# A change to a kernel

A Trainium2 kernel in Tile. Each change is traced through the code before it is run; then its result is given, and at the end why.

## The inputs

From the reference program:

~~~python
D_MODEL = 1024
BATCH = 1
SEQ = 512
DEPTH = 2
N_MIXERS = 4
D_FF = 2816
EPS = 1e-6
S5_GROUP = 16
S5_GROUPS = D_MODEL // S5_GROUP
S5_STATE = 64
DT_MIN = 1e-3
DT_MAX = 1e-1
CONV_W = 31
GM_CHUNK = 128
GM_E = 2 * D_MODEL
GM_HEADS = 8
HEAD_DIM = 64
AT_HEADS = D_MODEL // HEAD_DIM
PATTERNS = ((128, 1), (512, 4), (2048, 16))
N_PATTERNS = len(PATTERNS)
BLOCK = 128
NUM_BUCKETS = 32
MAX_DISTANCE = 2048
kernel_name = "hybrid_interleaved_s5_conv_gmlp_dilated_attn"
~~~

The reference program's inputs, by name, type and shape:

~~~text
x: float32 [1, 512, 1024]
norm_pre: float32 [2, 3, 1024]
norm_post: float32 [2, 3, 1024]
ffn_w1: float32 [2, 2, 1024, 2816]
ffn_w3: float32 [2, 2, 1024, 2816]
ffn_w2: float32 [2, 2, 2816, 1024]
rel_bias: float32 [32, 48]
s5_w_in: float32 [1, 1024, 1024]
s5_a_re: float32 [1, 64, 64]
s5_a_im: float32 [1, 64, 64]
s5_log_dt: float32 [1, 64]
s5_b_re: float32 [1, 64, 64, 16]
s5_b_im: float32 [1, 64, 64, 16]
s5_c_re: float32 [1, 64, 16, 64]
s5_c_im: float32 [1, 64, 16, 64]
s5_d: float32 [1, 1024]
s5_w_glu: float32 [1, 1024, 1024]
s5_b_glu: float32 [1, 1024]
s5_w_out: float32 [1, 1024, 1024]
cv_w_in: float32 [1, 1024, 2048]
cv_b_in: float32 [1, 2048]
cv_dw: float32 [1, 31, 1024]
cv_dw_b: float32 [1, 1024]
cv_ln_g: float32 [1, 1024]
cv_ln_b: float32 [1, 1024]
cv_w_out: float32 [1, 1024, 1024]
cv_b_out: float32 [1, 1024]
gm_w_in: float32 [0, 1024, 4096]
gm_b_in: float32 [0, 4096]
gm_ln_g: float32 [0, 2048]
gm_ln_b: float32 [0, 2048]
gm_w_s: float32 [0, 8, 128, 128]
gm_b_s: float32 [0, 8, 128]
gm_w_out: float32 [0, 2048, 1024]
gm_b_out: float32 [0, 1024]
at_w_qkv: float32 [0, 1024, 9216]
at_w_out: float32 [0, 1024, 1024]
~~~

## The kernel

This version passes the check below. Parts that the changes do not touch are left out, as marked.

~~~python
from contextlib import ExitStack
import concourse.bass as bass
import concourse.tile as tile
from concourse import mybir
from concourse._compat import with_exitstack
F32 = mybir.dt.float32
F32R = mybir.dt.float32r
AF = mybir.ActivationFunctionType
ALU = mybir.AluOpType
P = 128
T = 512
NK = 8
NF = 22
EPS_SUM = 1024e-6
V_PRE, V_POST, V_BGLU, V_CBIN, V_DWB, V_LNG, V_LNB, V_CBOUT, V_DW = 0, 48, 96, 104, 120, 128, 136, 144, 152
CONV_W = 31
ND = 9
C_TAPS = (31, 0, 21, None, None, None, 20, 17)
NL = 2
S5_ORDER = "ptskwdcgol"
C_DIAG = (0, 6)
BUD_D = (6, 7, 7, 18, 20, 21)
BUD_G = (6, 7, 7, 12, 13, 13)
FFN_AHEAD = 3
PACE_D = (5,) * 20
PACE_E = (2,) * 20
# ... lines 27 to 29 left out
def trunk(ctx: ExitStack, tc: tile.TileContext, h, plan):
    nc = tc.nc
    PE, ACT, DVE, POOL = nc.tensor, nc.scalar, nc.vector, nc.gpsimd
    ctx.enter_context(tc.manual_schedule())
    cpool = ctx.enter_context(tc.tile_pool(name="cpool", bufs=1))
    pages = ctx.enter_context(tc.tile_pool(name="pages", bufs=39))
    rawp = ctx.enter_context(tc.tile_pool(name="rawp", bufs=3))
    statp = ctx.enter_context(tc.tile_pool(name="statp", bufs=2))
    tmpp = ctx.enter_context(tc.tile_pool(name="tmpp", bufs=5))
    psp = ctx.enter_context(tc.tile_pool(name="psp", bufs=8, space=bass.MemoryType.PSUM))
    count = [0]
    def nm(s):
        count[0] += 1
        return f"{s}{count[0]}"
    def page(dt=F32R):
        return pages.tile([P, 2, T], dt, tag="pg", name=nm("pg"))
    def flat(v):
        return v.rearrange("p a b -> p (a b)")
    def tmp():
        return tmpp.tile([P, T], F32, tag="tmp", name=nm("tmp"))
    def psum():
        return psp.tile([P, T], F32, tag="ps", name=nm("ps"))
    x = cpool.tile([P, NK, T], F32, name="x")
    vec = cpool.tile([P, h["vec"].shape[1]], F32, name="vec")
    gsc = cpool.tile([P, 96], F32, name="gsc")
    ones = cpool.tile([P, P], F32, name="ones")
    eps = cpool.tile([P, 1], F32, name="eps")
    lng = cpool.tile([P, 8], F32, name="lng")
    units = [h[name][i] for name, i in plan["units"]]
    NU = len(units)
# ... lines 60 to 62 left out
    def w_dma(n):
        while ptr["dma"] <= min(n, NU - 1):
            r = rawp.tile([P, 1024], F32, tag="raw", name=nm("raw"))
            nc.sync.dma_start(out=r, in_=units[ptr["dma"]])
            raws[ptr["dma"]] = r
            ptr["dma"] += 1
    def want(n):
        while ptr["split"] <= min(n, NU - 1):
            u = ptr["split"]
            w_dma(u)
            r = raws.pop(u)
            hi, lo = page(), page()
            hv, lv = hi.rearrange("p a b -> p (a b)"), lo.rearrange("p a b -> p (a b)")
            ACT.copy(hv, r)
            lo_engine[0].tensor_tensor(lv, r, hv.bitcast(F32), op=ALU.subtract)
            halves[u] = tuple(v.rearrange("p (k m) -> p k m", m=P) for v in (hv, lv))
            ptr["split"] += 1
            w_dma(u + 3)
    def mm3(out, u, s, xh, xl, start, stop):
        hi, lo = halves[u]
        PE.matmul(out, lhsT=hi[:, s, :], rhs=xh, start=start, stop=False)
        PE.matmul(out, lhsT=hi[:, s, :], rhs=xl, start=False, stop=False)
        PE.matmul(out, lhsT=lo[:, s, :], rhs=xh, start=False, stop=stop)
    def stat(acc):
        ps = psum()
        PE.matmul(ps[:, : acc.shape[1]], lhsT=ones, rhs=acc, start=True, stop=True)
        return ps[:, : acc.shape[1]]
    def rsqrt_steps(ps, y):
        n = y.shape[1]
        y0, u = tmp()[:, :n], tmp()[:, :n]
        ACT.activation(y0, ps, AF.Abs_reciprocal_sqrt, bias=eps)
        return [
            lambda: DVE.scalar_tensor_tensor(u, y0, -0.5, y0, op0=ALU.mult, op1=ALU.mult),
            lambda: DVE.scalar_tensor_tensor(u, ps, EPS_SUM, u, op0=ALU.add, op1=ALU.mult),
            lambda: DVE.scalar_tensor_tensor(y, u, 1.5, y0, op0=ALU.add, op1=ALU.mult),
        ]
    def rsqrt(ps, y):
        for f in rsqrt_steps(ps, y):
            f()
    def stat_tile():
        return statp.tile([P, T], F32, tag="acc", name=nm("acc"))
    def y_tile():
        return statp.tile([P, T], F32, tag="y", name=nm("y"))
    bg = {q: [] for q in "DEKTQP"}
    def pump(q, n=1):
        while n and bg[q]:
            if next(bg[q][0], StopIteration) is StopIteration:
                bg[q].pop(0)
            else:
                n -= 1
    def flush():
        while any(bg.values()):
            for q in "DEQKTP":
                pump(q)
    FULL = slice(0, T)
    HALVES = (slice(0, T // 2), slice(T // 2, T))
    def split_hi(k, cs, xn, pre, acc2):
        ACT.activation(xn[k][:, 0, cs], x[:, k, cs], AF.Copy, scale=gsc[:, pre + k : pre + k + 1])
        if k == 0:
            ACT.activation(acc2[:, cs], x[:, k, cs], AF.Square)
        else:
            sq = tmp()
            ACT.activation(sq[:, cs], x[:, k, cs], AF.Square)
            POOL.tensor_tensor(acc2[:, cs], acc2[:, cs], sq[:, cs], op=ALU.add)
    def split_lo(k, cs, xn, pre):
        g = gsc[:, pre + k : pre + k + 1]
        DVE.scalar_tensor_tensor(
            xn[k][:, 1, cs], x[:, k, cs], g, xn[k][:, 0, cs].bitcast(F32), op0=ALU.mult, op1=ALU.subtract
        )
    def entry_step(k, cs, xn, u0, ps4, outs=range(4)):
        for j in outs:
            mm3(ps4[j][:, cs], u0 + j, k, xn[k][:, 0, cs], xn[k][:, 1, cs], k == 0, k == NK - 1)
    def start(pre):
        xn = [page() for _ in range(NK)]
        acc2 = stat_tile()
        ps4 = [psum() for _ in range(4)]
# ... lines 139 to 149 left out
    def entry_norm(e):
        ps = stat(e["acc2"])
        e["y"] = y_tile()
        rsqrt(ps, e["y"])
    def proj(u0, nk, rhs, post, nl, pre, xn, bias=None, lead=None):
        acc, acc2 = stat_tile(), stat_tile()
        hp = [page(F32) for _ in range(4)]
        hs = [hp[m // 2][:, m % 2, :] for m in range(NK)]
        un = u0 + nk
        def unit(m, k):
            return u0 + (m * nk + k) // 8, (m * nk + k) % 8
        def product(m, k, ps, cs):
            u, s = unit(m, k)
            mm3(ps, u, s, rhs[k][:, 0, cs], rhs[k][:, 1, cs], k == 0, k == nk - 1)
        def evac(m, ps, cs):
            plus(square(m, ps, cs), cs)
        def square(m, ps, cs):
            sq = tmp() if m else acc
            ACT.activation(sq[:, cs], ps, AF.Square, bias=0.0 if bias is None else bias[:, m : m + 1])
            return sq
        def plus(sq, cs):
            if sq is not acc:
                DVE.tensor_tensor(acc[:, cs], acc[:, cs], sq[:, cs], op=ALU.add)
        def copy(m, ps, cs):
            if bias is None:
                DVE.tensor_copy(hs[m][:, cs], ps)
            else:
                DVE.tensor_scalar(hs[m][:, cs], ps, bias[:, m : m + 1], None, op0=ALU.add)
        if lead is not None:
            want(unit(3, nk - 1)[0])
            ps4 = [psum() for _ in range(4)]
            for s in range(2 * nk + 2):
                ck = lead(s)
                if ck:
                    for m in range(4):
                        product(m, ck[1], ps4[m][:, ck[0]], ck[0])
            want(unit(4, nk - 1)[0])
            for m in range(4):
                evac(m, ps4[m], FULL)
                copy(m, ps4[m], FULL)
        pend = None
# ... lines 191 to 209 left out
        last = range(NK - nl, NK)
        A, B = HALVES
# ... lines 212 to 236 left out
        pb = psb[NK - 1]
        todo = [(cs, k) for cs in HALVES for k in range(NK)]
        ps4 = [psum() for _ in range(4)] if pre is not None else None
        ts = {}
        def scaled(cs, k):
            ts[cs.start, k] = t = tmp()
            DVE.tensor_tensor(t[:, cs], hs[k][:, cs], y[:, cs], op=ALU.mult)
        def added(cs, k):
            t = ts.pop((cs.start, k))
            DVE.scalar_tensor_tensor(
                x[:, k, cs], t[:, cs], gsc[:, post + k : post + k + 1], x[:, k, cs], op0=ALU.mult, op1=ALU.add
            )
            if pre is not None:
                split_hi(k, cs, xn, pre, acc2)
            else:
                (nc.sync, nc.scalar)[k % 2].dma_start(out=h["out"][:, k, cs], in_=x[:, k, cs])
        side = []
# ... lines 254 to 276 left out
        return {"xn": xn, "ps": ps4, "acc2": acc2, "u": un} if pre is not None else None
    def ffn(e, post, pre, new_xn=None):
        u0, xn = e["u"], e["xn"]
        g = []
        def evac(m, pa, pb):
            y = e["y"]
            a, b = tmp(), tmp()
            DVE.tensor_tensor(a, pa, y, op=ALU.mult)
            ACT.activation(a, a, AF.Silu)
            DVE.tensor_tensor(b, pb, y, op=ALU.mult)
            DVE.tensor_tensor(a, a, b, op=ALU.mult)
            t = page()
            ACT.copy(t[:, 0, :], a)
            DVE.tensor_tensor(t[:, 1, :], a, t[:, 0, :].bitcast(F32), op=ALU.subtract)
            g.append(t)
        pend = None
# ... lines 293 to 321 left out
    if any(k == "s5" for k, _ in plan["subs"]):
        drp = ctx.enter_context(tc.tile_pool(name="drp", bufs=1, space=bass.MemoryType.DRAM))
        tab_d = drp.tile([8, P, 3584], F32, name="tab_d")
        f_d = drp.tile([256, P], F32, name="f_d")
        u_d = drp.tile([8, P, T], F32, name="u_d")
        y_d = drp.tile([8, P, T], F32, name="y_d")
        m4 = cpool.tile([P, 32], F32, name="m4")
    def s5_params(tb, F):
# ... lines 330 to 336 left out
        def new():
            return free.pop()
        def tt(a, b, op, o=None):
            o = new() if o is None else o
            DVE.tensor_tensor(o, a, b, op=op)
            return o
        def ts(a, c, op, c2=None, op2=None, o=None):
            o = new() if o is None else o
            if op2 is None:
                DVE.tensor_scalar(o, a, c, None, op0=op)
            else:
                DVE.tensor_scalar(o, a, c, c2, op0=op, op1=op2)
            return o
        def stt(a, c, b, op, op2, o=None):
            o = new() if o is None else o
            DVE.scalar_tensor_tensor(o, a, c, b, op0=op, op1=op2)
            return o
        M, A, S = ALU.mult, ALU.add, ALU.subtract
        MAGIC = 12582912.0
        def rnd(v):
            ts(v, MAGIC, A, o=v)
            return ts(v, MAGIC, S, o=v)
        def give(*vs):
            free.extend(vs)
# ... lines 361 to 413 left out
        def cmul(a, b, o):
            t1, t2 = tt(a[0], b[0], M), tt(a[1], b[1], M)
            t3, t4 = tt(a[0], b[1], M), tt(a[1], b[0], M)
            tt(t1, t2, S, o=o[0])
            tt(t3, t4, A, o=o[1])
            give(t1, t2, t3, t4)
            return o
# ... lines 421 to 424 left out
        tt(dt, ai, M, o=v)
        cs, sn = new(), new()
# ... lines 427 to 442 left out
        tt(mag, cs, M, o=a1[0])
        tt(mag, sn, M, o=a1[1])
# ... lines 445 to 449 left out
        tt(mag, mag, M, o=mag)
        tt(mag, mag, M, o=m4)
# ... lines 452 to 454 left out
        tt(den, t2, A, o=den)
        DVE.reciprocal(den, den)
        f = (new(), new())
        tt(nr, ar, M, o=f[0])
# ... lines 459 to 461 left out
        tt(nr, ai, M, o=t2)
# ... lines 463 to 474 left out
        def turned():
            pst = [psum() for _ in range(2)]
            for a in range(2):
                PE.transpose(pst[a][:, :P], F[:, a * P : a * P + P], ident)
            bg["T"].append(store(pst))
            yield
        def store(pst):
            ft = tmp()[:, :256].rearrange("p (a c) -> p a c", a=2)
            for a in range(2):
                DVE.tensor_copy(ft[:, a, :], pst[a][:, :P])
            nc.sync.dma_start(out=f_d.rearrange("(a r) c -> r a c", a=2), in_=ft)
            yield
        bg["K"].append(turned())
    def s5_turn(tb):
        H = page(F32).rearrange("p r (q c) -> p r q c", c=16)
# ... lines 490 to 501 left out
        for i in range(8):
            E = page(F32).rearrange("p r (q c) -> p r q c", q=4)
# ... lines 504 to 516 left out
    def s5_in():
        M, A, S = ALU.mult, ALU.add, ALU.subtract
        def load(i):
            bt, fb = page(F32), page(F32)
            nc.sync.dma_start(out=flat(bt), in_=h["s5b"][i, :, :1024])
            for t in range(4):
                src = f_d[t * 64 + i * 8 : t * 64 + i * 8 + 8, :].rearrange("r c -> (r c)")
                nc.sync.dma_start(out=flat(fb)[32 * t : 32 * t + 32, :], in_=src.partition_broadcast(32))
            return bt, fb
# ... lines 526 to 538 left out
    def s5_ops(tb, F):
        M, A, S = ALU.mult, ALU.add, ALU.subtract
        Fv = F.rearrange("p (t i r q) -> p t i r q", t=4, i=8, r=2)
        quads = lambda z: z.rearrange("p (q k g) -> p q k g", q=4, k=4)
        def load(i):
            cb = page(F32)
            nc.sync.dma_start(out=flat(cb)[:, :640], in_=h["s5b"][i, :, 1024:])
            return flat(cb)[:, :640].rearrange("p (n q g) -> p n q g", n=5, q=4)
# ... lines 547 to 558 left out
        def toeplitz(i, v, bx, ps):
            mm = bx[:, 0, :]
            DVE.memset(mm, 0.0)
            mv, pv = quads(mm), quads(ps)
            for t in range(4):
                s = slice(32 * t, 32 * t + 32)
                DVE.tensor_copy(mv[s, :, t:4, :], pv[s, :, 0 : 4 - t, :])
                DVE.tensor_tensor(mv[s, :, t, :], mv[s, :, t, :], v[s, 4], op=A)
            nc.sync.dma_start(out=tab_d[i, :, 3072:3584], in_=mm)
            yield
# ... lines 569 to 608 left out
        def params():
            p0, p1 = (flat(page(F32)) for _ in range(2))
            F, tb = p0[:, 640:896], {}
            for j, n in enumerate(("ar", "ai", "nar", "nai")):
                tb[n] = p0[:, 160 * j : 160 * j + 160].rearrange("p (q k) -> p q k", k=5)
            for j, n in enumerate(("er", "ei")):
                tb[n] = p1[:, 224 * j : 224 * j + 224].rearrange("p (j q) -> p j q", j=7)
            tb["turn"] = lambda: bg["E"].append(s5_turn(tb))
            yield from s5_params(tb, F)
            bg["Q"].append(s5_ops(tb, F))
            bg["P"].append(s5_in())
        bg["D"].append(params())
    def s5(e, post, pre):
        u0, xn = e["u"], e["xn"]
        M, A, D = ALU.mult, ALU.add, ALU.subtract
# ... lines 624 to 626 left out
        def load(i, parts):
            if not 0 <= i <= 7:
                return
            for a in parts:
                v = page(F32)
                w = 512 if a == 3 else 1024
                nc.sync.dma_start(out=flat(v)[:, :w], in_=tab_d[i, :, 1024 * a : 1024 * a + w])
                tabs.setdefault(i, {})[a] = v.rearrange("p r (q s) -> p r q s", q=4)
        def stacked(d):
            return d.rearrange("(t f) (q c) -> (f q) t c", t=4, q=4)
        def stack(i):
            if i <= 7:
                u = tmp()
                DVE.tensor_tensor(u, banks.pop(i), e["y"], op=M)
                nc.sync.dma_start(out=stacked(u_d[i]), in_=quad(u))
        def unstack(i):
            if i <= 7:
                nc.sync.dma_start(out=tabs[i][3][:, 1].rearrange("p q c -> p (q c)"), in_=u_d[i])
        def inputs(i):
            p, mu = tabs[i][0], tabs[i][3]
            wk[i] = [quad(psum()) for _ in range(2)]
            for r, b in enumerate(wk[i]):
                for j in range(4):
                    PE.matmul(b[:, j, :], lhsT=p[:, r, j, :], rhs=mu[:, 1, j, :], start=True, stop=True)
        def decay(i):
            if i <= 7:
                cf[i] = stat_tile()
                ACT.copy(quad(cf[i])[:, :, 1:], m4[:, 4 * i : 4 * i + 4].unsqueeze(2).to_broadcast([P, 4, n]))
                POOL.memset(quad(cf[i])[:, :, 0:1], 0.0)
        def turn(i):
            b0, b1 = wk[i]
            c, s = tabs[i][2][:, 0], tabs[i][2][:, 1]
            X, Y = (page(F32).rearrange("p r (q c) -> p r q c", q=4) for _ in range(2))
            DVE.tensor_tensor(X[:, 0], b0, c, op=M)
            DVE.tensor_tensor(Y[:, 0], b1, s, op=M)
            POOL.tensor_tensor(X[:, 0], X[:, 0], Y[:, 0], op=A)
            DVE.tensor_tensor(X[:, 1], b1, c, op=M)
            DVE.tensor_tensor(Y[:, 1], b0, s, op=M)
            POOL.tensor_tensor(X[:, 1], X[:, 1], Y[:, 1], op=D)
            wk[i] = X, Y
        def scan(i):
            X, Y = wk[i]
            f = cf.pop(i)
            for r in range(2):
                DVE.tensor_tensor_scan(
                    Y[:, r].rearrange("p q c -> p (q c)"), f, X[:, r].rearrange("p q c -> p (q c)"), 0.0, op0=M, op1=A
                )
        def back(i):
            X, Y = wk[i]
            c, s = (tabs[i][2][:, r, :, :n] for r in range(2))
            S = st[i] = page(F32).rearrange("p r (q c) -> p r q c", q=4)
            POOL.memset(S[:, :, :, 0:1], 0.0)
            DVE.tensor_tensor(S[:, 1, :, 1:], Y[:, 0, :, :n], s, op=M)
            POOL.tensor_tensor(X[:, 1, :, :n], Y[:, 1, :, :n], s, op=M)
            POOL.tensor_tensor(Y[:, 1, :, :n], Y[:, 1, :, :n], c, op=M)
            DVE.tensor_tensor(X[:, 0, :, :n], Y[:, 0, :, :n], c, op=M)
            POOL.tensor_tensor(S[:, 1, :, 1:], S[:, 1, :, 1:], Y[:, 1, :, :n], op=A)
        def state(i):
            X, Y = wk.pop(i)
            DVE.tensor_tensor(st[i][:, 0, :, 1:], X[:, 0, :, :n], X[:, 1, :, :n], op=D)
        def outputs(i):
            q, mu = tabs[i][1], tabs[i][3]
            del tabs[i]
            S = st.pop(i)
# ... lines 691 to 697 left out
        def gelu(i, ps):
            ys[i] = tmp()
            ACT.activation(ys[i], ps, AF.Gelu_apprx_tanh)
        def y_out(i):
            if i >= 0:
                nc.sync.dma_start(out=y_d[i], in_=ys.pop(i))
        def y_in(i):
            if i >= 0:
                if i % 2 == 0:
                    yf[i], yf[i + 1] = (lambda v: (v[:, 0, :], v[:, 1, :]))(page(F32))
                nc.sync.dma_start(out=quad(yf[i]), in_=stacked(y_d[i]))
        def parts(i):
            if i >= 0:
                t = yhl[i] = page()
                ACT.copy(t[:, 0, :], yf[i])
                DVE.tensor_tensor(t[:, 1, :], yf[i], t[:, 0, :].bitcast(F32), op=D)
        banks = {j: e["ps"][j] for j in range(4)}
        cf = {}
        def win(j, norm=False):
            want(u0 + j)
            banks[j] = psum()
            for k in range(NK):
                mm3(banks[j], u0 + j, k, xn[k][:, 0, :], xn[k][:, 1, :], k == 0, k == NK - 1)
                if norm and k == 4:
                    entry_norm(e)
        g0 = u0 + 8
        def glu_step(j0, bank, k):
            if k >= 0:
                for j in range(4):
                    mm3(bank[j], g0 + j0 + j, k, yhl[k][:, 0, :], yhl[k][:, 1, :], k == 0, k == NK - 1)
# ... lines 728 to 798 left out
        h4.extend(psum() for _ in range(4))
# ... lines 800 to 813 left out
    if any(k == "conv" for k, _ in plan["subs"]):
        drc = ctx.enter_context(tc.tile_pool(name="drc", bufs=1, space=bass.MemoryType.DRAM))
        z_d = drc.tile([8, P, T], F32, name="z_d")
        c_d = drc.tile([8, P, T], F32, name="c_d")
    def conv(e, post, pre):
        u0, xn = e["u"], e["xn"]
        M, A, S = ALU.mult, ALU.add, ALU.subtract
        nat = lambda v: v.rearrange("p (c t) -> p t c", t=4)
        per = lambda v: v.rearrange("p (t c) -> p t c", t=4)
        quad = lambda v: v.rearrange("p (q c) -> p q c", q=4)
        cp = [page(F32) for _ in range(4)]
        cs = [cp[i // 2][:, i % 2, :] for i in range(NK)]
        nk = stat_tile()
        zs, ops = {}, {}
        queue = {"D": [], "G": []}
        fin = []
        def dw(i, w):
            return vec[:, V_DW + 31 * i + w : V_DW + 31 * i + w + 1]
        def gate(i, pa, pb):
            y = e["y"]
            a, b = tmp(), tmp()
            DVE.tensor_tensor(b, pb, y, op=M)
            ACT.activation(b, b, AF.Sigmoid, bias=vec[:, V_CBIN + 8 + i : V_CBIN + 9 + i])
            DVE.tensor_tensor(a, pa, y, op=M)
            bi = vec[:, V_CBIN + i : V_CBIN + i + 1]
            if C_TAPS[i] is None:
                DVE.scalar_tensor_tensor(a, a, bi, b, op0=A, op1=M)
                nc.sync.dma_start(out=z_d[i], in_=a)
                z = pages.tile([P, 4, P + 8], F32, tag="pg", name=nm("pg"))
                DVE.memset(z[:, :, 0:8], 0.0)
                src = z_d[i].rearrange("(q f) (t c) -> t f q c", q=4, t=4)
                for t in range(4):
                    nc.sync.dma_start(out=z[32 * t : 32 * t + 32, :, 8:], in_=src[t])
                zs[i] = z
                return
            z = flat(page(F32))
            DVE.memset(z[:, 0:32], 0.0)
            DVE.scalar_tensor_tensor(nat(z[:, 32:544]), per(a), bi, per(b), op0=A, op1=M)
            n = C_TAPS[i]
            fp = flat(page(F32)) if n else None
            f = [fp[:, :T], fp[:, T:]] if n else None
            if n:
                queue["D"].append(taps_dve(i, z, n, f))
            m = C_DIAG[i - 6] if i >= 6 else 0
            if m:
                diags.append((i, z, n, m))
            if n < CONV_W:
                queue["G"].append(taps_pool(i, z, n, m, f))
        def total(i, a, b, eng):
            eng.tensor_tensor(per(cs[i]), nat(a), nat(b), op=A)
            fin.append(lambda: shifted(i))
        def taps_dve(i, z, n, acc):
            for w in range(n):
                v = z[:, 2 + w : 2 + w + T]
                a = acc[w % 2]
                if w == 0 and i == NK - 1:
                    DVE.scalar_tensor_tensor(nat(a), nat(v), dw(i, w), per(nk), op0=M, op1=A)
                elif w == 0:
                    DVE.tensor_scalar(a, v, dw(i, w), None, op0=M)
                elif w == 1:
                    DVE.tensor_scalar(a, v, dw(i, w), vec[:, V_DWB + i : V_DWB + i + 1], op0=M, op1=A)
                else:
                    DVE.scalar_tensor_tensor(a, v, dw(i, w), a, op0=M, op1=A)
                yield
            if n < CONV_W:
                DVE.tensor_tensor(acc[0], acc[0], acc[1], op=A)
            else:
                total(i, acc[0], acc[1], DVE)
            yield
        def diagonals():
            for i, z, n, m in diags:
                op = flat(page(F32))
                nc.sync.dma_start(out=op[:, : m * P], in_=h["diag"][i - 6, :, n * P : (n + m) * P])
                ps = psum()
                for j in range(m):
                    w = n + j
                    PE.matmul(
                        ps, lhsT=op[:, j * P : j * P + P], rhs=z[:, 2 + w : 2 + w + T], start=j == 0, stop=j == m - 1
                    )
                more[i] = ps
            diags.clear()
        diags, more = [], {}
        def taps_pool(i, z, n, m, part):
            bufs = [v[:, j, :] for v in [page(F32) for _ in range(3)] for j in range(2)]
            acc, free = bufs[0], bufs[1:]
            for w in range(n + m, CONV_W):
                v = z[:, 2 + w : 2 + w + T]
                if w == n + m:
                    b = vec[:, V_DWB + i : V_DWB + i + 1] if n == 0 else 0.0
                    ACT.activation(acc, v, AF.Identity, scale=dw(i, w), bias=b)
                else:
                    a = free[w % 5]
                    ACT.activation(a, v, AF.Copy, scale=dw(i, w))
                    if w < CONV_W - 1 or n:
                        POOL.tensor_tensor(acc, acc, a, op=A)
                    else:
                        total(i, acc, a, POOL)
                yield
            if n:
                fin.append(lambda: both(i, acc, part[0]))
        def both(i, a, b):
            if i in more:
                DVE.tensor_tensor(b, more[i], b, op=A)
            if i == NK - 1:
                ends.extend((a, b))
            else:
                total(i, a, b, DVE)
        def shifted(i):
            if i == 0:
                ps = psum()
                PE.matmul(ps, lhsT=ones, rhs=cs[0], start=True, stop=True)
                fin.append(lambda: shift(ps))
            fin.append(lambda: sums_of(i))
        def shift(ps):
            ACT.activation(nk, ps, AF.Copy, scale=-1.0 / P)
            have.append(0)
        have = []
        seen = []
        def sums_of(i):
            if not have:
                fin.append(lambda: sums_of(i))
                return
            if C_TAPS[i] is None:
                DVE.scalar_tensor_tensor(cs[i], cs[i], vec[:, V_DWB + i : V_DWB + i + 1], nk, op0=A, op1=A)
            else:
                DVE.tensor_tensor(cs[i], cs[i], nk, op=A)
            sq = tmp()
            ACT.activation(sq, cs[i], AF.Square)
            seen.append((cs[i], sq))
        def add_sums():
            if not ps12:
                ps12.extend(psum()[:, : T // 2] for _ in range(4))
            while seen:
                first = not added
                c, sq = seen.pop(0)
                for n, ps in enumerate(ps12):
                    PE.matmul(ps, lhsT=ones, rhs=(c, sq)[n % 2][:, HALVES[n // 2]], start=first, stop=False)
                added.append(0)
        ps12, added, ends = [], [], []
        def operators(i):
            t = C_TAPS[:i].count(None)
            op = []
            for a in range(5):
                v = flat(page(F32))
                n = min(1024, 4 * ND * P - 1024 * a)
                nc.sync.dma_start(out=v[:, :n], in_=h["toep"][t, :, 1024 * a : 1024 * a + n])
                op += [v[:, P * d : P * d + P] for d in range(n // P)]
            ops[i] = op
        def banded(i):
            z, op = zs.pop(i), ops.pop(i)
            ps = psum()
            for q in range(4):
                for d in range(ND):
                    PE.matmul(
                        ps[:, q * P : q * P + P],
                        lhsT=op[ND * q + d],
                        rhs=z[:, q, 8 - d : 8 - d + P],
                        start=d == 0,
                        stop=d == ND - 1,
                    )
            return i, ps
        def unstack(i, ps):
            c = page(F32)[:, 0, :]
            ACT.copy(c, ps)
            back.append((i, c))
        def fetch():
            while back:
                i, c = back.pop()
                dst = c_d[i].rearrange("(q f) (t c) -> t f q c", q=4, t=4)
                for t in range(4):
                    nc.sync.dma_start(out=dst[t], in_=quad(c[32 * t : 32 * t + 32, :]))
                nc.sync.dma_start(out=cs[i], in_=c_d[i])
                fin.append(lambda: shifted(i))
        def step(kind, n):
            while n and queue[kind]:
                if next(queue[kind][0], StopIteration) is StopIteration:
                    queue[kind].pop(0)
                else:
                    n -= 1
        def finish():
            now, fin[:] = list(fin), []
            for f in now:
                f()
        banks = [i for i in range(NK) if C_TAPS[i] is None]
        back, done = [], None
        pend = None
        want(u0 + 7)
        operators(banks[0])
        for i in range(2, NK):
            want(u0 + 2 * i + 1)
            pa, pb = psum(), psum()
            for j, ps in enumerate((pa, pb)):
                for k in range(NK):
                    mm3(ps, u0 + 2 * i + j, k, xn[k][:, 0, :], xn[k][:, 1, :], k == 0, k == NK - 1)
                    if i == 2 and j == 0 and k == 4:
                        entry_norm(e)
                if j == 0 and i - 2 in banks:
                    done = banded(i - 2)
            want(u0 + 2 * i + 3)
            if i == 2:
                ACT.preload_act_table(AF.Sigmoid)
                for n in range(2):
                    gate(n, e["ps"][2 * n], e["ps"][2 * n + 1])
            else:
                gate(*pend)
                fetch()
            pend = i, pa, pb
            finish()
            step("D", BUD_D[i - 2])
            step("G", BUD_G[i - 2])
            if i in banks and i > banks[0]:
                operators(i)
            if done:
                unstack(*done)
                done = None
        gate(*pend)
        fetch()
        diagonals()
        want(u0 + 16 + 3)
        while queue["D"] or queue["G"]:
            step("D", 2)
            step("G", 1)
            if len(added) < 5:
                finish()
                add_sums()
        while fin:
            finish()
            add_sums()
        ACT.preload_act_table(AF.Abs_reciprocal_sqrt)
        q, v, y0, w = tmp(), tmp(), tmp(), tmp()
        yp = page(F32)
        y, my = yp[:, 0, :], yp[:, 1, :]
        cz = cs[NK - 1]
        for n, c in enumerate(HALVES):
            t = slice(2 * n, 2 * n + 2)
            DVE.tensor_tensor(per(cz)[:, t], nat(ends[0])[:, t], nat(ends[1])[:, t], op=A)
            ACT.activation(w[:, c], cz[:, c], AF.Square)
            PE.matmul(ps12[2 * n], lhsT=ones, rhs=cz[:, c], start=False, stop=True)
            PE.matmul(ps12[2 * n + 1], lhsT=ones, rhs=w[:, c], start=False, stop=True)
        for n, c in enumerate(HALVES):
            ACT.activation(q[:, c], ps12[2 * n], AF.Square, scale=1.0 / 32)
            DVE.tensor_tensor(v[:, c], ps12[2 * n + 1], q[:, c], op=S)
            ACT.activation(y0[:, c], v[:, c], AF.Abs_reciprocal_sqrt, bias=eps)
        ACT.preload_act_table(AF.Silu)
        def newton(n):
            c = HALVES[n]
            return [
                lambda: DVE.scalar_tensor_tensor(w[:, c], y0[:, c], -0.5, y0[:, c], op0=M, op1=M),
                lambda: DVE.scalar_tensor_tensor(w[:, c], v[:, c], EPS_SUM, w[:, c], op0=A, op1=M),
                lambda: DVE.scalar_tensor_tensor(y[:, c], w[:, c], 1.5, y0[:, c], op0=A, op1=M),
                lambda: DVE.scalar_tensor_tensor(my[:, c], ps12[2 * n], 1.0 / 1024, y[:, c], op0=M, op1=M),
            ]
        for f in newton(0):
            f()
        side = newton(1)
        rhs = [page() for _ in range(NK)]
        todo = [(c, k) for c in HALVES for k in range(NK)]
        def lead(s):
            if s < len(todo):
                c, k = todo[s]
                DVE.tensor_tensor(cs[k][:, c], cs[k][:, c], y[:, c], op=M)
                if side:
                    side.pop(0)()
                DVE.tensor_tensor(cs[k][:, c], cs[k][:, c], my[:, c], op=S)
                ACT.activation(
                    cs[k][:, c], cs[k][:, c], AF.Silu, scale=lng[:, k : k + 1], bias=vec[:, V_LNB + k : V_LNB + k + 1]
                )
                ACT.copy(rhs[k][:, 0, c], cs[k][:, c])
            if s >= 2:
                c, k = todo[s - 2]
                DVE.tensor_tensor(rhs[k][:, 1, c], cs[k][:, c], rhs[k][:, 0, c].bitcast(F32), op=S)
                return c, k
        return proj(
            u0 + 16, NK, rhs, post, NL, pre, [page() for _ in range(NK)], bias=vec[:, V_CBOUT : V_CBOUT + 8], lead=lead
        )
    nc.scalar.dma_start(out=vec, in_=h["vec"])
    for k in range(NK):
        nc.sync.dma_start(out=x[:, k, :], in_=h["x"][:, k, :])
# ... lines 1092 to 1110 left out
        pre = subs[i + 1][1] * 8 if i + 1 < len(subs) else None
        post = 48 + idx * 8
# ... lines 1113 to 1122 left out
    def cols(v):
        return v.reshape(-1, P).T
    def square(w):
        return np.ascontiguousarray(w.reshape(-1, P, w.shape[1] // P, P).transpose(2, 1, 0, 3)).reshape(-1, P, 1024)
# ... lines 1127 to 1195 left out
SUBS = [("ffn", 0), ("s5", 1), ("ffn", 2), ("ffn", 3), ("conv", 4), ("ffn", 5)]
def kernel(**inputs):
# ... lines 1198 to 1202 left out
    h = {n: nc.dram_tensor(n, v.shape, mybir.dt.from_np(v.dtype), kind="ExternalInput").ap() for n, v in arrays.items()}
    h["out"] = nc.dram_tensor("out", (P, NK, T), F32, kind="ExternalOutput").ap()
# ... lines 1205 to 1210 left out
~~~

## The check

Each version is built for the chip and then run in the instruction-level simulator with its race detector on. The run must end, and the outputs must be finite and agree with the reference within bounds. A version can fail by a data race, a semaphore race, a deadlock, NaN or inf, wrong values, a read of memory that it has not written, or a refusal by the build. The simulator fills memory that was never written with NaN and refuses most reads of bytes that still belong to an earlier tile. Tile gives a tile its slot at its first write; tiles of one tag take their slots in the order in which the code first writes them, while other ready work may be reordered; a deadlock over slots is found when the kernel is built.

## Change 1, to the kernel above

~~~diff
--- before.py
+++ after.py
@@ -15,12 +15,13 @@
 V_PRE, V_POST, V_BGLU, V_CBIN, V_DWB, V_LNG, V_LNB, V_CBOUT, V_DW = 0, 48, 96, 104, 120, 128, 136, 144, 152
 CONV_W = 31
 ND = 9
-C_TAPS = (31, 0, 21, None, None, None, 20, 17)
+C_TAPS = (31, 0, 21, None, None, None, 0, 0)
 NL = 2
 S5_ORDER = "ptskwdcgol"
-C_DIAG = (0, 6)
-BUD_D = (6, 7, 7, 18, 20, 21)
-BUD_G = (6, 7, 7, 12, 13, 13)
+C_LAST = ((16, 3), (16, 3), (16, 3), (16, 3))
+BUD_D = (6, 7, 7, 18, 12, 12, 12, 12)
+BUD_G = (6, 7, 7, 12, 7, 7, 7, 7)
+BUD_T = (4, 3)
 FFN_AHEAD = 3
 PACE_D = (5,) * 20
 PACE_E = (2,) * 20
@@ -151,16 +152,16 @@
         ps = stat(e["acc2"])
         e["y"] = y_tile()
         rsqrt(ps, e["y"])
-    def proj(u0, nk, rhs, post, nl, pre, xn, bias=None, lead=None):
+    def proj(u0, nk, rhs, post, nl, pre, xn, bias=None, lead=None, part=None):
         acc, acc2 = stat_tile(), stat_tile()
         hp = [page(F32) for _ in range(4)]
         hs = [hp[m // 2][:, m % 2, :] for m in range(NK)]
         un = u0 + nk
         def unit(m, k):
             return u0 + (m * nk + k) // 8, (m * nk + k) % 8
-        def product(m, k, ps, cs):
+        def product(m, k, ps, cs, part=lambda v, cs: v[:, cs]):
             u, s = unit(m, k)
-            mm3(ps, u, s, rhs[k][:, 0, cs], rhs[k][:, 1, cs], k == 0, k == nk - 1)
+            mm3(ps, u, s, part(rhs[k][:, 0, :], cs), part(rhs[k][:, 1, :], cs), k == 0, k == nk - 1)
         def evac(m, ps, cs):
             plus(square(m, ps, cs), cs)
         def square(m, ps, cs):
@@ -182,7 +183,8 @@
                 ck = lead(s)
                 if ck:
                     for m in range(4):
-                        product(m, ck[1], ps4[m][:, ck[0]], ck[0])
+                        cut = part or (lambda v, cs: v[:, cs])
+                        product(m, ck[1], cut(ps4[m], ck[0]), ck[0], cut)
             want(unit(4, nk - 1)[0])
             for m in range(4):
                 evac(m, ps4[m], FULL)
@@ -818,25 +820,31 @@
     def conv(e, post, pre):
         u0, xn = e["u"], e["xn"]
         M, A, S = ALU.mult, ALU.add, ALU.subtract
+        ALL, EARLY, LATE = (0, T), (0, T // 2), (T // 2, T)
         nat = lambda v: v.rearrange("p (c t) -> p t c", t=4)
-        per = lambda v: v.rearrange("p (t c) -> p t c", t=4)
         quad = lambda v: v.rearrange("p (q c) -> p q c", q=4)
         cp = [page(F32) for _ in range(4)]
         cs = [cp[i // 2][:, i % 2, :] for i in range(NK)]
         nk = stat_tile()
-        zs, ops = {}, {}
+        zs, ops, fs, gs = {}, {}, {}, {}
         queue = {"D": [], "G": []}
-        fin = []
+        fin, have, seen, with_shift = [], [], [], set()
+        def per(v, seg):
+            return v.rearrange("p (t c) -> p t c", t=4)[:, :, seg[0] // 4 : seg[1] // 4]
         def dw(i, w):
             return vec[:, V_DW + 31 * i + w : V_DW + 31 * i + w + 1]
-        def gate(i, pa, pb):
+        def taps(i, seg):
+            return C_LAST[2 * (seg is LATE) + i - 6] if i >= 6 else (C_TAPS[i], 0)
+        def gate(i, pa, pb, seg):
             y = e["y"]
             a, b = tmp(), tmp()
-            DVE.tensor_tensor(b, pb, y, op=M)
-            ACT.activation(b, b, AF.Sigmoid, bias=vec[:, V_CBIN + 8 + i : V_CBIN + 9 + i])
-            DVE.tensor_tensor(a, pa, y, op=M)
+            pv = lambda v: per(v, seg)
+            DVE.tensor_tensor(pv(b), pv(pb), pv(y), op=M)
+            ACT.activation(pv(b), pv(b), AF.Sigmoid, bias=vec[:, V_CBIN + 8 + i : V_CBIN + 9 + i])
+            DVE.tensor_tensor(pv(a), pv(pa), pv(y), op=M)
             bi = vec[:, V_CBIN + i : V_CBIN + i + 1]
-            if C_TAPS[i] is None:
+            n, m = taps(i, seg)
+            if n is None:
                 DVE.scalar_tensor_tensor(a, a, bi, b, op0=A, op1=M)
                 nc.sync.dma_start(out=z_d[i], in_=a)
                 z = pages.tile([P, 4, P + 8], F32, tag="pg", name=nm("pg"))
@@ -846,28 +854,29 @@
                     nc.sync.dma_start(out=z[32 * t : 32 * t + 32, :, 8:], in_=src[t])
                 zs[i] = z
                 return
-            z = flat(page(F32))
-            DVE.memset(z[:, 0:32], 0.0)
-            DVE.scalar_tensor_tensor(nat(z[:, 32:544]), per(a), bi, per(b), op0=A, op1=M)
-            n = C_TAPS[i]
-            fp = flat(page(F32)) if n else None
-            f = [fp[:, :T], fp[:, T:]] if n else None
+            if i not in zs:
+                zs[i] = flat(page(F32))
+                DVE.memset(zs[i][:, 0:32], 0.0)
+            z = zs[i]
+            DVE.scalar_tensor_tensor(nat(z[:, 32 + seg[0] : 32 + seg[1]]), pv(a), bi, pv(b), op0=A, op1=M)
+            if n and i not in fs:
+                fp = flat(page(F32))
+                fs[i] = [fp[:, :T], fp[:, T:]]
             if n:
-                queue["D"].append(taps_dve(i, z, n, f))
-            m = C_DIAG[i - 6] if i >= 6 else 0
+                queue["D"].append(taps_dve(i, z, seg, n, n + m == CONV_W))
             if m:
-                diags.append((i, z, n, m))
-            if n < CONV_W:
-                queue["G"].append(taps_pool(i, z, n, m, f))
-        def total(i, a, b, eng):
-            eng.tensor_tensor(per(cs[i]), nat(a), nat(b), op=A)
-            fin.append(lambda: shifted(i))
-        def taps_dve(i, z, n, acc):
+                diags.append((i, z, seg, n, m))
+            if n + m < CONV_W:
+                queue["G"].append(taps_pool(i, z, seg, n, m))
+        def taps_dve(i, z, seg, n, alone):
+            lo, hi = seg
+            acc = [v[:, lo:hi] for v in fs[i]]
             for w in range(n):
-                v = z[:, 2 + w : 2 + w + T]
+                v = z[:, 2 + w + lo : 2 + w + hi]
                 a = acc[w % 2]
-                if w == 0 and i == NK - 1:
-                    DVE.scalar_tensor_tensor(nat(a), nat(v), dw(i, w), per(nk), op0=M, op1=A)
+                if w == 0 and have:
+                    DVE.scalar_tensor_tensor(nat(a), nat(v), dw(i, w), per(nk, seg), op0=M, op1=A)
+                    with_shift.add((i, seg))
                 elif w == 0:
                     DVE.tensor_scalar(a, v, dw(i, w), None, op0=M)
                 elif w == 1:
@@ -875,81 +884,89 @@
                 else:
                     DVE.scalar_tensor_tensor(a, v, dw(i, w), a, op0=M, op1=A)
                 yield
-            if n < CONV_W:
+            if not alone:
                 DVE.tensor_tensor(acc[0], acc[0], acc[1], op=A)
             else:
-                total(i, acc[0], acc[1], DVE)
+                both(i, seg, acc[0], acc[1])
             yield
         def diagonals():
-            for i, z, n, m in diags:
+            for i, z, seg, n, m in diags:
                 op = flat(page(F32))
                 nc.sync.dma_start(out=op[:, : m * P], in_=h["diag"][i - 6, :, n * P : (n + m) * P])
-                ps = psum()
+                lo, hi = seg
+                ps = psum()[:, : hi - lo]
                 for j in range(m):
-                    w = n + j
-                    PE.matmul(
-                        ps, lhsT=op[:, j * P : j * P + P], rhs=z[:, 2 + w : 2 + w + T], start=j == 0, stop=j == m - 1
-                    )
-                more[i] = ps
+                    v = z[:, 2 + n + j + lo : 2 + n + j + hi]
+                    PE.matmul(ps, lhsT=op[:, j * P : j * P + P], rhs=v, start=j == 0, stop=j == m - 1)
+                more[i, seg] = ps
             diags.clear()
         diags, more = [], {}
-        def taps_pool(i, z, n, m, part):
-            bufs = [v[:, j, :] for v in [page(F32) for _ in range(3)] for j in range(2)]
+        def taps_pool(i, z, seg, n, m):
+            lo, hi = seg
+            if i not in gs:
+                gs[i] = [v[:, j, :] for v in [page(F32) for _ in range(3)] for j in range(2)]
+            bufs = [v[:, lo:hi] for v in gs[i]]
             acc, free = bufs[0], bufs[1:]
             for w in range(n + m, CONV_W):
-                v = z[:, 2 + w : 2 + w + T]
+                v = z[:, 2 + w + lo : 2 + w + hi]
                 if w == n + m:
                     b = vec[:, V_DWB + i : V_DWB + i + 1] if n == 0 else 0.0
                     ACT.activation(acc, v, AF.Identity, scale=dw(i, w), bias=b)
                 else:
                     a = free[w % 5]
                     ACT.activation(a, v, AF.Copy, scale=dw(i, w))
-                    if w < CONV_W - 1 or n:
+                    if w < CONV_W - 1 or n or m:
                         POOL.tensor_tensor(acc, acc, a, op=A)
                     else:
-                        total(i, acc, a, POOL)
+                        total(i, seg, acc, a, POOL)
                 yield
             if n:
-                fin.append(lambda: both(i, acc, part[0]))
-        def both(i, a, b):
-            if i in more:
-                DVE.tensor_tensor(b, more[i], b, op=A)
-            if i == NK - 1:
-                ends.extend((a, b))
-            else:
-                total(i, a, b, DVE)
-        def shifted(i):
+                fin.append(lambda: both(i, seg, acc, fs[i][0][:, lo:hi]))
+            elif m:
+                fin.append(lambda: total(i, seg, more[i, seg], acc, DVE))
+        def both(i, seg, a, b):
+            if (i, seg) in more:
+                DVE.tensor_tensor(b, more[i, seg], b, op=A)
+            total(i, seg, a, b, DVE)
+        def total(i, seg, a, b, eng):
+            eng.tensor_tensor(per(cs[i], seg), nat(a), nat(b), op=A)
+            fin.append(lambda: shifted(i, seg))
+        def shifted(i, seg):
             if i == 0:
                 ps = psum()
                 PE.matmul(ps, lhsT=ones, rhs=cs[0], start=True, stop=True)
                 fin.append(lambda: shift(ps))
-            fin.append(lambda: sums_of(i))
+            fin.append(lambda: sums_of(i, seg))
         def shift(ps):
             ACT.activation(nk, ps, AF.Copy, scale=-1.0 / P)
             have.append(0)
-        have = []
-        seen = []
-        def sums_of(i):
+        def sums_of(i, seg):
             if not have:
-                fin.append(lambda: sums_of(i))
+                fin.append(lambda: sums_of(i, seg))
                 return
-            if C_TAPS[i] is None:
+            c = per(cs[i], seg)
+            if taps(i, seg)[0] is None:
                 DVE.scalar_tensor_tensor(cs[i], cs[i], vec[:, V_DWB + i : V_DWB + i + 1], nk, op0=A, op1=A)
-            else:
-                DVE.tensor_tensor(cs[i], cs[i], nk, op=A)
+            elif (i, seg) not in with_shift:
+                DVE.tensor_tensor(c, c, per(nk, seg), op=A)
             sq = tmp()
-            ACT.activation(sq, cs[i], AF.Square)
-            seen.append((cs[i], sq))
+            ACT.activation(per(sq, seg), c, AF.Square)
+            seen.append((seg, cs[i], sq))
         def add_sums():
-            if not ps12:
-                ps12.extend(psum()[:, : T // 2] for _ in range(4))
             while seen:
-                first = not added
-                c, sq = seen.pop(0)
-                for n, ps in enumerate(ps12):
-                    PE.matmul(ps, lhsT=ones, rhs=(c, sq)[n % 2][:, HALVES[n // 2]], start=first, stop=False)
-                added.append(0)
-        ps12, added, ends = [], [], []
+                seg, c, sq = seen.pop(0)
+                if seg not in sums:
+                    sums[seg], added[seg] = [psum() for _ in range(2)], 0
+                first, added[seg] = added[seg] == 0, added[seg] + 1
+                last = added[seg] == (6 if seg is ALL else 2)
+                for ps, v in zip(sums[seg], (c, sq)):
+                    PE.matmul(per(ps, seg), lhsT=ones, rhs=per(v, seg), start=first, stop=last)
+                if seg is ALL and last:
+                    sp = page(F32)
+                    for j in range(2):
+                        ACT.copy(sp[:, j, :], sums[seg][j])
+                        most.append(sp[:, j, :])
+        sums, added, most = {}, {}, []
         def operators(i):
             t = C_TAPS[:i].count(None)
             op = []
@@ -983,7 +1000,7 @@
                 for t in range(4):
                     nc.sync.dma_start(out=dst[t], in_=quad(c[32 * t : 32 * t + 32, :]))
                 nc.sync.dma_start(out=cs[i], in_=c_d[i])
-                fin.append(lambda: shifted(i))
+                fin.append(lambda: shifted(i, ALL))
         def step(kind, n):
             while n and queue[kind]:
                 if next(queue[kind][0], StopIteration) is StopIteration:
@@ -994,97 +1011,110 @@
             now, fin[:] = list(fin), []
             for f in now:
                 f()
+        def drain(d=2, g=1):
+            while queue["D"] or queue["G"]:
+                step("D", d)
+                step("G", g)
+            while fin:
+                finish()
+                if fin:
+                    add_sums()
         banks = [i for i in range(NK) if C_TAPS[i] is None]
         back, done = [], None
+        wins = [(i, ALL) for i in range(2, 6)] + [(i, half) for half in (EARLY, LATE) for i in (6, 7)]
         pend = None
         want(u0 + 7)
         operators(banks[0])
-        for i in range(2, NK):
-            want(u0 + 2 * i + 1)
+        for s, (i, seg) in enumerate(wins):
+            want(u0 + min(2 * i + 1, 15))
             pa, pb = psum(), psum()
             for j, ps in enumerate((pa, pb)):
                 for k in range(NK):
-                    mm3(ps, u0 + 2 * i + j, k, xn[k][:, 0, :], xn[k][:, 1, :], k == 0, k == NK - 1)
+                    o, xh, xl = ps, xn[k][:, 0, :], xn[k][:, 1, :]
+                    if seg is not ALL:
+                        o, xh, xl = (per(v, seg) for v in (o, xh, xl))
+                    mm3(o, u0 + 2 * i + j, k, xh, xl, k == 0, k == NK - 1)
                     if i == 2 and j == 0 and k == 4:
                         entry_norm(e)
-                if j == 0 and i - 2 in banks:
-                    done = banded(i - 2)
-            want(u0 + 2 * i + 3)
-            if i == 2:
+                if j == 0 and s in banks:
+                    done = banded(s)
+                if j == 0:
+                    add_sums()
+            want(u0 + min(2 * i + 3, 15))
+            if s == 0:
                 ACT.preload_act_table(AF.Sigmoid)
                 for n in range(2):
-                    gate(n, e["ps"][2 * n], e["ps"][2 * n + 1])
+                    gate(n, e["ps"][2 * n], e["ps"][2 * n + 1], ALL)
+            elif s == 7:
+                hold = pend
             else:
                 gate(*pend)
                 fetch()
-            pend = i, pa, pb
+            pend = i, pa, pb, seg
             finish()
-            step("D", BUD_D[i - 2])
-            step("G", BUD_G[i - 2])
+            step("D", BUD_D[s])
+            step("G", BUD_G[s])
             if i in banks and i > banks[0]:
                 operators(i)
             if done:
                 unstack(*done)
                 done = None
-        gate(*pend)
-        fetch()
+            if s == 6:
+                diagonals()
         diagonals()
+        add_sums()
+        drain()
+        add_sums()
+        for v in (hold, pend):
+            gate(*v)
         want(u0 + 16 + 3)
-        while queue["D"] or queue["G"]:
-            step("D", 2)
-            step("G", 1)
-            if len(added) < 5:
-                finish()
+        ln = {}
+        def norm(half):
+            yp = page(F32)
+            q, v, y0, w, y, my, s1, ps1, ps2, m1, m2 = (
+                per(v, half) for v in [tmp() for _ in range(4)] + [yp[:, 0, :], yp[:, 1, :], nk] + sums[half] + most
+            )
+            DVE.tensor_tensor(s1, ps1, m1, op=A)
+            ACT.activation(q, s1, AF.Square, scale=1.0 / 32)
+            DVE.tensor_tensor(v, ps2, m2, op=A)
+            DVE.tensor_tensor(v, v, q, op=S)
+            ACT.preload_act_table(AF.Abs_reciprocal_sqrt)
+            ACT.activation(y0, v, AF.Abs_reciprocal_sqrt, bias=eps)
+            ACT.preload_act_table(AF.Silu)
+            DVE.scalar_tensor_tensor(w, y0, -0.5, y0, op0=M, op1=M)
+            DVE.scalar_tensor_tensor(w, v, EPS_SUM, w, op0=A, op1=M)
+            DVE.scalar_tensor_tensor(y, w, 1.5, y0, op0=A, op1=M)
+            DVE.scalar_tensor_tensor(my, s1, 1.0 / 1024, y, op0=M, op1=M)
+            ln[half] = y, my
+        rhs = [page() for _ in range(NK)]
+        todo = [(half, k) for half in (EARLY, LATE) for k in range(NK)]
+        def lead(s):
+            if s == 0:
+                norm(EARLY)
+            if s in (1, 2):
+                diagonals()
+            if s < NK:
+                step("D", BUD_T[0])
+                step("G", BUD_T[1])
+            if s == NK:
+                drain()
                 add_sums()
-        while fin:
-            finish()
-            add_sums()
-        ACT.preload_act_table(AF.Abs_reciprocal_sqrt)
-        q, v, y0, w = tmp(), tmp(), tmp(), tmp()
-        yp = page(F32)
-        y, my = yp[:, 0, :], yp[:, 1, :]
-        cz = cs[NK - 1]
-        for n, c in enumerate(HALVES):
-            t = slice(2 * n, 2 * n + 2)
-            DVE.tensor_tensor(per(cz)[:, t], nat(ends[0])[:, t], nat(ends[1])[:, t], op=A)
-            ACT.activation(w[:, c], cz[:, c], AF.Square)
-            PE.matmul(ps12[2 * n], lhsT=ones, rhs=cz[:, c], start=False, stop=True)
-            PE.matmul(ps12[2 * n + 1], lhsT=ones, rhs=w[:, c], start=False, stop=True)
-        for n, c in enumerate(HALVES):
-            ACT.activation(q[:, c], ps12[2 * n], AF.Square, scale=1.0 / 32)
-            DVE.tensor_tensor(v[:, c], ps12[2 * n + 1], q[:, c], op=S)
-            ACT.activation(y0[:, c], v[:, c], AF.Abs_reciprocal_sqrt, bias=eps)
-        ACT.preload_act_table(AF.Silu)
-        def newton(n):
-            c = HALVES[n]
-            return [
-                lambda: DVE.scalar_tensor_tensor(w[:, c], y0[:, c], -0.5, y0[:, c], op0=M, op1=M),
-                lambda: DVE.scalar_tensor_tensor(w[:, c], v[:, c], EPS_SUM, w[:, c], op0=A, op1=M),
-                lambda: DVE.scalar_tensor_tensor(y[:, c], w[:, c], 1.5, y0[:, c], op0=A, op1=M),
-                lambda: DVE.scalar_tensor_tensor(my[:, c], ps12[2 * n], 1.0 / 1024, y[:, c], op0=M, op1=M),
-            ]
-        for f in newton(0):
-            f()
-        side = newton(1)
-        rhs = [page() for _ in range(NK)]
-        todo = [(c, k) for c in HALVES for k in range(NK)]
-        def lead(s):
+                norm(LATE)
             if s < len(todo):
-                c, k = todo[s]
-                DVE.tensor_tensor(cs[k][:, c], cs[k][:, c], y[:, c], op=M)
-                if side:
-                    side.pop(0)()
-                DVE.tensor_tensor(cs[k][:, c], cs[k][:, c], my[:, c], op=S)
-                ACT.activation(
-                    cs[k][:, c], cs[k][:, c], AF.Silu, scale=lng[:, k : k + 1], bias=vec[:, V_LNB + k : V_LNB + k + 1]
-                )
-                ACT.copy(rhs[k][:, 0, c], cs[k][:, c])
+                half, k = todo[s]
+                y, my = ln[half]
+                c = per(cs[k], half)
+                DVE.tensor_tensor(c, c, y, op=M)
+                DVE.tensor_tensor(c, c, my, op=S)
+                ACT.activation(c, c, AF.Silu, scale=lng[:, k : k + 1], bias=vec[:, V_LNB + k : V_LNB + k + 1])
+                ACT.copy(per(rhs[k][:, 0, :], half), c)
             if s >= 2:
-                c, k = todo[s - 2]
-                DVE.tensor_tensor(rhs[k][:, 1, c], cs[k][:, c], rhs[k][:, 0, c].bitcast(F32), op=S)
-                return c, k
+                half, k = todo[s - 2]
+                hi, lo = (per(rhs[k][:, j, :], half) for j in range(2))
+                DVE.tensor_tensor(lo, per(cs[k], half), hi.bitcast(F32), op=S)
+                return half, k
         return proj(
-            u0 + 16, NK, rhs, post, NL, pre, [page() for _ in range(NK)], bias=vec[:, V_CBOUT : V_CBOUT + 8], lead=lead
+            u0 + 16, NK, rhs, post, NL, pre, [page() for _ in range(NK)], bias=vec[:, V_CBOUT : V_CBOUT + 8], lead=lead, part=per
         )
     nc.scalar.dma_start(out=vec, in_=h["vec"])
     for k in range(NK):
~~~

### Trace

1. The diff, in its order.
- Constants: `C_TAPS[6:8]` becomes 0, 0. `C_DIAG` goes and `C_LAST` gives (16, 3) to blocks 6 and 7 in each half. `BUD_D` and `BUD_G` get 8 entries, and `BUD_T` is new.
- `proj`/`product`: a `part` view replaces `v[:, cs]` in the lead path. It touches `ps4` and `rhs`.
- `conv` head: `per(v, seg)`, `taps(i, seg)`, and dicts `fs`, `gs`; `gate` works per segment on `tmp`, `z` and `pg` pages.
- `taps_dve`, `diagonals`, `taps_pool`, `both`, `total`, `shifted`, `sums_of` carry `seg`.
- `add_sums`: two `ps` banks per segment instead of four, and an SBUF copy `most` of the ALL sums.
- Window loop: 8 windows, with 6 and 7 run twice. `hold` is new, as are `drain` and `norm`; `lead` carries LATE taps and the second norm.

2. Segment geometry. `per(v, EARLY)` is [P, 4, 64] at columns 128t+0..63, and LATE is 128t+64..127. `nat` of a 256-wide slice gives natural index 4c+t with c 0..63. Natural 0..255 maps to c 0..63 and 256..511 to c 64..127, so `per(cs[i], seg)` and `nat(a)` agree in shape and position.

3. Does an EARLY tap read unwritten `z`? The highest index is w=30: `z[:, 32 : 288]`. EARLY writes `z[:, 32:288]` and the memset covers 0..31. LATE reads from 258 up to 543; the LATE write covers 288..543. That closes the suspicion.

4. Names. `taps(i, seg)` uses `seg is LATE`; the same tuple object travels through `wins`, `pend` and `gate`. Blocks 0..5 give (C_TAPS[i], 0). Block 0 has `alone` true (31) and reaches `total` through `both`. Block 1 has n=m=0 and takes the POOL `total` at w=30. The `norm` unpack has 4+3+2+2 = 11 values for 11 names.

5. Can `both` read `fs` before the DVE taps finish? D steps are 32 for block 0, 22 for block 2, 17 for 6E, 17 for 7E.
- Cumulative budget D: 6, 13, 20, 38, 50, 62, 74, 86. Block 2 ends at 54 (s=5), 6E at 71 (s=6), and 7E has 15 of 17 at s=7.
- G needs 31, 10, 12, 12, with cumulative 6, 13, 20, 32, 39, 46, 53, 60. Block 2 ends at 41 (s=5), so `both(2)` runs in the s=6 `finish`. 6E ends at 53 and its `fin` entry appears at s=7.
- `drain` finishes both queues before calling `finish`, so 6E and 7E are complete.
- LATE: `lead` 0..7 steps D 32 of 34 and G 24. No `finish` is called until `drain()` at s=8, which empties D first. Order holds.

6. `nk` and `have`. `shifted(0)` runs at s=4, and `shift` at s=5, before the s=5 `step("D", 12)` whose last 8 steps start 6E. So 6E takes `w == 0 and have` and enters `with_shift`; `sums_of` then skips the second addition. Blocks 0 and 2 start before `have` and get `nk` in `sums_of`. The same holds once for each other block.

7. `norm(EARLY)` writes `s1` into `per(nk, EARLY)` while LATE taps still need `nk`. The LATE first taps read `per(nk, LATE)`, which is disjoint. `norm(LATE)` comes after `drain`. All EARLY readers of `nk` were traced earlier, on DVE.

8. Are sums complete? ALL sees blocks 0, 1, 3 at s=6's `add_sums`, 4 at s=7, 5 after the loop, and 2 in the drain. That is six, so `last` fires and `most` is filled before any `norm`. Each half sees 6 and 7: two, `last` true. The EARLY pair reaches `seen` in the last `finish`, and the explicit `add_sums()` after `drain()` takes it. LATE has the same call in `lead` at s=8. First trip `start=True` applies to each bank alone, since every sum has its own `ps` tile.

9. PSUM banks, 8 available.
- s=6: window pair 2, the s=5 pair 2 (freed by `gate`), ALL sums 2, then EARLY `more` 2: at most 6.
- s=7: hold 2, new pair 2, ALL 2, `more` 2 = 8, the tightest point. Nothing further is first written until `drain`.
- There `both` reads `more` and the ALL sums are copied by `ACT.copy` before `sums[EARLY]` is first written: 4 + 2 = 6.
- Lead: `norm(EARLY)` frees 2, `more` LATE 2 + `ps4` 4 = 6, and the LATE sums come after `both` frees `more`. Even without that freeing it is 8. No cycle.

10. `tmp`, 5 slots. `seen` holds a `sq` until `add_sums`. At s=5 three are held (0, 1, 3), after that window's `gate`. At s=6 `add_sums` in the window precedes the next gate. One is held at s=6, one at s=7, two at the end of `drain`, taken by `add_sums()` before the two gates. `norm` uses four, written in order q, v, y0, w, with nothing held.

11. Pages, 39.
- s=3 before `banded(3)`, an upper bound that also counts pages not yet written: xn 8, weights 4, cp 4, block 0 two, block 1 four, block 2 two, operators 10, z3 1 = 35. This part is as in the earlier version.
- s=4 before `banded(4)`, counted likewise: 8+4+4+5+5+1+5+1 = 33.
- s=6, counted likewise: 8 xn, 8 weights (units 12..15 kept for LATE), 4 cp, 10 for blocks 6 and 7, 2 diagonals, 1 copy = 33.
- Lead s=1: cp 4, blocks 6 and 7 ten, weights 8, rhs 8, `sp` 1, `yp` 1, diagonals 2 = 34. `hp` and the new xn are first written after the lead. It fits.

12. Stat tiles: tag `acc` has 2 slots, e's acc2 and `nk`. The new `acc` is first written in `evac` after the lead, `acc2` later still; `nk` is last read in `norm(LATE)` before that.

13. Matmul with `per` views: output [P, 4, 64] lies in one bank, 256 columns, and rhs has the same shape. In `ps4` the LATE `start=True` clears the bank's bits, as the Trainium skill states for `first_mm` (bits, not data). The EARLY group ended at s=9 with k=7, and LATE k=0 is issued at s=10; the EARLY data stay. No group is open across the clear. The strided output sets only its own columns.

14. Lead values. At s, `hi` is written; at s+2, `lo` is formed and `(half, k)` returned, so `product` reads written `rhs` columns. `ps4` positions equal `rhs` positions, hence the FULL `evac` sees the usual layout. Other `product` calls use the default slice, identical to before.

15. `norm` algebra: s1 = half sum + ALL sum, q = (s1/32)² = s1²/1024, v = sum of squares − q, and my = s1·y/1024. This matches the removed lines. The bias enters at DVE tap w=1 only; pool gets 0.0 as n=16.

16. Diagonals: `h["diag"][i - 6, :, n*P:(n+m)*P]` now also needs row 0 and taps 16..18. The layout lines (`lay_out`) are left out and the diff leaves them unchanged; the printed index form addresses by absolute tap, so nothing printed contradicts it.

17. Weighing. No fault was found on any schedule. The riskiest new access is `both` for the halves reading `more[i, seg]` and `fs`, closed by `while queue["D"] or queue["G"]` ahead of `finish()` in `drain`. The 8-bank point at s=7 is next, closed by `both` and `ACT.copy` preceding `sums[EARLY]`. What remains is the unseen diagonal layout and the strided float32r operands. The forecast is a pass.

Verdict before the run: it passes the check (chance of passing: 80 in 100).

### Result

The version passed the check.

## Why change 1 passed

A near version deadlocked:

~~~text
DeadlockException: Deadlock detected!
Tile tmp1673_11562 (needed by I-11566, InstTensorTensor from kernel.py::844) is waiting for a slot of tag 'tmp' of pool 'tmpp' (bufs=5); all of that tag's slots are held by tmp1653_11368, tmp1654_11371, tmp1655_11374, tmp1666_11471, tmp1674_11563.
If the tiles on a line above must be live at the same time, raise bufs= for their tag or give some of them another tag.
  line 1235, in kernel: with tile.TileContext(nc) as tc:
~~~

From that version to this one (the hunks that bear on the fault; 5 others are left out):

~~~diff
--- before.py
+++ after.py
@@ -1044,4 +1039,6 @@
                 if j == 0 and s in banks:
                     done = banded(s)
+                if j == 0:
+                    add_sums()
             want(u0 + min(2 * i + 3, 15))
             if s == 0:
@@ -1049,4 +1046,6 @@
                 for n in range(2):
                     gate(n, e["ps"][2 * n], e["ps"][2 * n + 1], ALL)
+            elif s == 7:
+                hold = pend
             else:
                 gate(*pend)
@@ -1063,20 +1062,21 @@
             if s == 6:
                 diagonals()
-        early = [v for v in queue["D"] + queue["G"]]
         diagonals()
         add_sums()
+        drain()
+        add_sums()
+        for v in (hold, pend):
+            gate(*v)
         want(u0 + 16 + 3)
-        lasts = {q: queue[q] for q in "DG"}
-        drain(EARLY)
-        add_sums()
-        gate(*pend)
         ln = {}
         def norm(half):
-            q, v, y0, w = (tmp()[:, : T // 2] for _ in range(4))
-            ps1, ps2 = sums[half]
             yp = page(F32)
-            y, my = (yp[:, j, : T // 2] for j in range(2))
-            ACT.activation(q, ps1, AF.Square, scale=1.0 / 32)
-            DVE.tensor_tensor(v, ps2, q, op=S)
+            q, v, y0, w, y, my, s1, ps1, ps2, m1, m2 = (
+                per(v, half) for v in [tmp() for _ in range(4)] + [yp[:, 0, :], yp[:, 1, :], nk] + sums[half] + most
+            )
+            DVE.tensor_tensor(s1, ps1, m1, op=A)
+            ACT.activation(q, s1, AF.Square, scale=1.0 / 32)
+            DVE.tensor_tensor(v, ps2, m2, op=A)
+            DVE.tensor_tensor(v, v, q, op=S)
             ACT.preload_act_table(AF.Abs_reciprocal_sqrt)
             ACT.activation(y0, v, AF.Abs_reciprocal_sqrt, bias=eps)
~~~

The tag that ran out in the near version is the five-slot `tmp`. Each `sq` from `sums_of` keeps its slot until the matmuls in `add_sums` read it, while `gate` needs two more.

In the window loop the squares of blocks 0, 1 and 3 appear in the `finish()` of s=5, and block 4's in that of s=6. The near version has no `add_sums()` inside the loop, and at s=7 it gates `pend`, block 6's late half. Four squares plus `b` fill five slots, so `a` waits. The reads that would free a slot are written later, after the loop.

The message agrees: tmp1674 is `b` and tmp1673 is `a`. The run 1653, 1654, 1655 and then 1666 are likely the three squares and block 4's. At s=6 the near version sat at exactly 3+2=5.

Here `if j == 0:` / `add_sums()` empties `seen` before each gate, and `hold = pend` also moves the late gate behind `drain()` and `add_sums()`. By count either edit alone would clear this deadlock (not run). The rule that slots go in the order of first writes comes from the stated check; that a slot frees only after its tile's last access is a reading of the message, in which all five are still held.

On a chip. No chip run of this version is shown, and a pass in the simulator leaves that open.

The trace in hindsight. Step 10 decided it: it counts the squares held per window and names the `add_sums` ahead of the next gate, which is what the near version lacked. Recounted: D 71 for block 6 early against a cumulative 74, G 53, 8 PSUM banks at s=7, pages at most 35, 33, 33 and 34, and 11 names in `norm`. Step 17 ranked `more`/`fs` and PSUM as the riskiest places and left out `tmp`, the tag that broke nearby. Step 16 rested on the left-out `lay_out`. The pass settles that doubt about the `diag` layout, and the strided float32r operands for the build and simulator only.

To carry over. When work is split into more segments under a fixed-size tag, count at each gate the tiles whose only reader is a deferred call such as `add_sums`, and check that this call is written before the next tiles of that tag.
